# A change to a kernel

A Trainium2 kernel in Tile for eight cores. Each change is traced through the code before it is run; then its result is given, and at the end why.

## The inputs

From the reference program:

~~~python
D_MODEL = 1024
BATCH = 1
SEQ = 512
DEPTH = 1
DEC_BATCH = 1
DEC_SEQ = 1024
PAST_LEN = 128
GRID_W = 64
HEAD_DIM = 64
N_Q_HEADS = 8
N_KV_HEADS = 2
Q_PER_KV = N_Q_HEADS // N_KV_HEADS
ATTN_WIDTH = N_Q_HEADS * HEAD_DIM
KV_WIDTH = N_KV_HEADS * HEAD_DIM
POOL_WINDOWS = (2, 4, 8, 16)
N_POOL_GROUPS = len(POOL_WINDOWS)
POOL_WIDTH = D_MODEL - ATTN_WIDTH
POOL_GROUP_DIM = POOL_WIDTH // N_POOL_GROUPS
MIX_WIDTH = ATTN_WIDTH + POOL_WIDTH
IN_WIDTH = ATTN_WIDTH + 2 * KV_WIDTH + POOL_WIDTH
D_FF = 4 * D_MODEL
Q_BLOCK = 128
ROPE_THETA = 10000.0
EPS = 1e-6
kernel_name = "hymba_attn_pool_encoder"
_drawn_inputs = setup_float32
def setup_float32(seed: int = 0) -> dict:
    key = jax.random.key(0)
    ks = jax.random.split(key, 13)
    f32 = jnp.float32
    def nrm(k, shape, scale):
        return jax.random.normal(k, shape, f32) * scale
    return {
        "x_prompt": nrm(ks[0], (BATCH, SEQ, D_MODEL), 1.0),
        "x_sample": nrm(ks[1], (DEC_BATCH, DEC_SEQ, D_MODEL), 1.0),
        "norm1_g": 1.0 + nrm(ks[2], (DEPTH, D_MODEL), 0.05),
        "w_in": nrm(ks[3], (DEPTH, D_MODEL, IN_WIDTH), D_MODEL ** -0.5),
        "q_norm_g": 1.0 + nrm(ks[4], (DEPTH, HEAD_DIM), 0.05),
        "k_norm_g": 1.0 + nrm(ks[5], (DEPTH, HEAD_DIM), 0.05),
        "w_pool": nrm(ks[6], (DEPTH, N_POOL_GROUPS, POOL_GROUP_DIM, POOL_GROUP_DIM), POOL_GROUP_DIM ** -0.5),
        "pool_scale": 1.0 + nrm(ks[7], (DEPTH, POOL_WIDTH), 0.1),
        "w_out": nrm(ks[8], (DEPTH, MIX_WIDTH, D_MODEL), MIX_WIDTH ** -0.5),
        "norm2_g": 1.0 + nrm(ks[9], (DEPTH, D_MODEL), 0.05),
        "w_up": nrm(ks[10], (DEPTH, D_MODEL, D_FF), D_MODEL ** -0.5),
        "w_down": nrm(ks[11], (DEPTH, D_FF, D_MODEL), D_FF ** -0.5),
    }
def setup_float32(seed=0):
    import zlib
    import numpy as np
    out = dict(_drawn_inputs(seed))
    spreads = {}
    factors = {'q_norm_g': 8.0, 'k_norm_g': 8.0}
    for name, (base, spread) in spreads.items():
        noise = np.random.default_rng([zlib.crc32(name.encode()), seed]).standard_normal(out[name].shape)
        drawn = base * np.exp(spread * noise) if base else spread * noise
        out[name] = __import__('jax').numpy.asarray(drawn.astype(out[name].dtype))
    for name, factor in factors.items():
        out[name] = (out[name] * factor).astype(out[name].dtype)
    return out
def setup_inputs():
    return {k: jnp.asarray(v).astype(jnp.bfloat16) for k, v in setup_float32(0).items()}
~~~

## The kernel

This version passes the check below. Lines that stand in the diff are not repeated here, as marked.

~~~python
import numpy as np
import concourse.bass as bass
from concourse import mybir
BF = mybir.dt.bfloat16
FH = mybir.dt.float16
F32 = mybir.dt.float32
AF = mybir.ActivationFunctionType
OP = mybir.AluOpType
AX = mybir.AxisListType
NC = 8
EPS = 1e-6
GROUP = [list(range(NC))]
def input_shard_spec():
    return {}
def _rope_tables():
    inv = 10000.0 ** (-np.arange(16, dtype=np.float64) / 16)
    def cs(tokens):
        ang = np.stack([(tokens // 64)[:, None] * inv, (tokens % 64)[:, None] * inv], 1)
        c, s = np.cos(ang), np.sin(ang)
        cc = np.stack([c, c], 2).reshape(len(tokens), 64)
        ss = np.stack([-s, s], 2).reshape(len(tokens), 64)
        return np.concatenate([cc, ss], 1)
    t = np.zeros((NC, 128, 256), np.float16)
    for r in range(NC):
        t[r, :, :128] = cs(128 * r + np.arange(128))
        b = cs(64 * r + np.arange(64))
        t[r, :, 128:] = np.concatenate([b, b], 0)
    return t
def _pool_tables():
    t = np.zeros((NC, 128, 4 * 128 + 4 * 192), np.float16)
    for r in range(NC):
        for g, w in enumerate((2, 4, 8, 16)):
            def coef(S, tok, s):
                lo = min(max(tok - w // 2, 0), S)
                hi = min(max(tok - w // 2 + w, 0), S)
                return (1.0 / (hi - lo) if lo <= s < hi else 0.0) - (1.0 if s == tok else 0.0)
            for i in range(128):
                tok = 128 * r + i
                for a in range(128):
                    t[r, a, g * 128 + i] = coef(1024, tok, 128 * r + a)
                for a in range(8):
                    if r > 0:
                        t[r, 80 + a, 512 + g * 192 + i] = coef(1024, tok, 128 * r - 8 + a)
                    if r < NC - 1:
                        t[r, 88 + a, 512 + g * 192 + i] = coef(1024, tok, 128 * r + 128 + a)
            for i in range(64):
                tok = 64 * r + i
                for a in range(64):
                    t[r, a, 512 + g * 192 + 128 + i] = coef(512, tok, 64 * r + a)
                for a in range(8):
                    if r > 0:
                        t[r, 64 + a, 512 + g * 192 + 128 + i] = coef(512, tok, 64 * r - 8 + a)
                    if r < NC - 1:
                        t[r, 72 + a, 512 + g * 192 + 128 + i] = coef(512, tok, 64 * r + 64 + a)
    return t
def kernel(tc, ins, outs):
    nc = tc.nc
    xp, xs = ins["x_prompt"], ins["x_sample"]
    w_in, w_out, w_up, w_down = (ins[k] for k in ("w_in", "w_out", "w_up", "w_down"))
    rope_d = nc.inline_tensor(_rope_tables(), name="rope_tab")
    pool_d = nc.inline_tensor(_pool_tables(), name="pool_tab")
    with tc.sbuf_pool(name="sb", bufs=1) as sb, tc.psum_pool(name="ps", bufs=2) as pp:
        cur = {}
        def at(region, shape, dt, name):
            base, limit, pos = cur[region]
            n = 1
            for s in shape[1:]:
                n *= s
            n *= 4 if dt == F32 else 2
            n = (n + 31) // 32 * 32
            assert pos + n <= limit, (region, name, pos + n - limit)
            cur[region][2] = pos + n
            return sb.tile(shape, dt, name=name, offset=base + pos)
        def region(name, base, limit):
            cur[name] = [base, limit, 0]
        region("win", 0, 20480)
        region("wout", 20480, 16384)
        region("wup", 36864, 65536)
        region("wdn", 102400, 65536)
        region("main", 167936, 44800)
        region("pt", 0, 20480)
        region("late", 0, 20480)
# ... lines 83 to 90 stand in the diff
        wu = [at("wup", [128, 8, 1024], BF, f"wu{c}") for c in range(4)]
        wd = [[at("wdn", [128, 8, 512], BF, f"wd{c}_{n}") for n in range(2)] for c in range(3)]
        xA = at("early", [128, 1024], BF, "xA")
        xB = at("early", [96, 1024], BF, "xB")
        xg = at("early", [128, 8, 224], BF, "xg")
        sq = at("early", [128, 512], F32, "sq")
        sqk = [at("early", [128, 128], FH, f"sqk{i}") for i in range(2)]
        t1 = at("early", [128, 512], FH, "t1")
        t2 = at("early", [128, 512], FH, "t2")
        qn = at("early", [128, 512], FH, "qn")
        rows = at("main", [20, 128], BF, "rows")
        ident = at("main", [128, 128], BF, "ident")
        identh = at("main", [128, 128], FH, "identh")
        identf = at("main", [128, 128], F32, "identf")
        comb = at("main", [128, 128], F32, "comb")
        rope = at("main", [128, 2, 2, 64], FH, "rope")
        ropeq = at("main", [128, 2, 2, 64], FH, "ropeq")
        ropek = at("main", [128, 2, 2, 64], FH, "ropek")
        zz = at("main", [128, 512], BF, "zz")
        gqk = at("main", [128, 2, 64], BF, "gqk")
        ptab = at("main", [128, 1280], FH, "ptab")
        cols = at("main", [128, 20], F32, "cols")
        st = at("main", [128, 64], F32, "st")
        rsq = at("main", [128, 64], F32, "rsq")
        xT = at("main", [128, 8, 192], BF, "xT")
        vA = at("main", [128, 130], BF, "vA")
        vB = at("main", [64, 130], BF, "vB")
# ... lines 118 to 123 stand in the diff
        qaA = at("main", [128, 8, 65], FH, "qaA")
        qaB = at("main", [128, 4, 65], FH, "qaB")
        QTA = at("main", [128, 8, 128], FH, "QTA")
        QTB = at("main", [128, 4, 128], FH, "QTB")
        QT2A = at("main", [128, 8, 128], FH, "QT2A")
        QT2B = at("main", [128, 4, 128], FH, "QT2B")
        pm = at("main", [128, 16], F32, "pm")
        uA = at("main", [128, 512], BF, "uA")
        uB = at("main", [96, 512], BF, "uB")
        dT = at("main", [128, 4, 192], BF, "dT")
        wp = at("main", [128, 4, 128], BF, "wp")
        mixT = at("main", [128, 8, 192], BF, "mixT")
        aA = at("main", [128, 8, 64], BF, "aA")
# ... lines 137 to 159 stand in the diff
        nc.scalar.dma_start(out=xB[80:88, :], in_=xs[0, bass.ds(prv * 128 + 120, 8), :])
        nc.scalar.dma_start(out=xB[88:96, :], in_=xs[0, bass.ds(nxt * 128, 8), :])
# ... lines 162 to 195 stand in the diff
            nc.vector.tensor_tensor(xg[:, hf * 4:hf * 4 + 4, 0:128], tpA[:, hf * 4:hf * 4 + 4, :],
                                    g1[:, hf * 4:hf * 4 + 4].unsqueeze(2).to_broadcast([128, 4, 128]), OP.mult)
# ... lines 198 to 213 stand in the diff
            for ab in range(2):
                eng.tensor_tensor(dst[:, ab, 0, :], rope[:, ab, 0, :], g, OP.mult)
# ... lines 216 to 268 stand in the diff
            nc.tensor.transpose(tpk[:, g, 128:192], kfB[:, g * 64:(g + 1) * 64], identh[0:64, 0:64])
# ... lines 270 to 280 stand in the diff
        nc.sync.dma_start(out=wo[:], in_=wov)
        wuv = w_up[0].rearrange("(k p) f -> p k f", p=128)
# ... lines 283 to 352 stand in the diff
            nc.gpsimd.tensor_copy(KTB[0:65, kv], KT[0:65, kv, :, 128:192].rearrange("p r (k i) -> p k r i", i=16))
        class Grp:
            pass
        def mk(isA, gi):
            G = Grp()
            G.isA, G.gi, G.nM = isA, gi, 4 if isA else 2
            G.nS = 2 if isA else 1
            kv = gi // 2 if isA else gi
            qa, QT1, QT2 = (qaA, QTA, QT2A) if isA else (qaB, QTB, QT2B)
            b = gi * 2
            def M(i):
                s1 = pp.tile([128, 512], F32, name="s1", tag="s1")
                if isA:
                    h, half = b + i // 2, i % 2
                    nc.tensor.matmul(s1[:], QT1[:, h, :], KT[:, kv, half * 4:(half + 1) * 4, 0:128], start=True, stop=True)
                    nc.vector.tensor_reduce(pm[:, h * 2 + half:h * 2 + half + 1], s1[:], AX.X, OP.max)
                    if i == 3:
                        nc.vector.tensor_reduce(qa[:, b:b + 2, 64], pm[:, gi * 4:gi * 4 + 4].rearrange("p (h t) -> p h t", t=2),
                                                AX.X, OP.max, negate=True)
                else:
                    nc.tensor.matmul(s1[:], QT1[:, b + i, :], KT[:, kv, :, 128:192], start=True, stop=True)
                    nc.vector.tensor_reduce(qa[:, b + i, 64:65], s1[:], AX.X, OP.max, negate=True)
            def TQ():
                tq = pp.tile([65, 2, 128], FH, name="tq", tag="m")
                for hh in range(2):
                    nc.tensor.transpose(tq[:, hh, :], qa[:, b + hh, :], identh[:])
                nc.scalar.copy(QT2[0:65, b:b + 2, :], tq[:])
            def S2(c):
                rhs = QT2[:, b:b + 2, :]
                s2 = pp.tile([128, 4, 256], F32, name="s2", tag="s2")
                for i in range(4):
                    lhs = KT[:, kv, c * 4 + i, 0:128] if isA else KTB[:, kv, i].rearrange("p r i -> p (r i)")
                    nc.tensor.matmul(s2[:, i, :], lhs, rhs, start=True, stop=True)
                dst = ptA[:, gi, c * 4:(c + 1) * 4, :] if isA else ptB[:, gi]
                nc.scalar.activation(dst, s2[:], AF.Exp)
            def PV():
                o = pp.tile([128, 130], F32, name="o", tag="m")
                n = 8 if isA else 4
                pt, V = (ptA, VA) if isA else (ptB, VB)
                for kt in range(n):
                    for hh in range(2):
                        nc.tensor.matmul(o[:, hh * 65:(hh + 1) * 65], pt[:, gi, kt, hh * 128:(hh + 1) * 128],
                                         V[:, kt, kv * 65:(kv + 1) * 65], start=kt == 0 and hh == 0, stop=kt == n - 1,
                                         skip_group_check=True)
                ov = o[:].rearrange("p (h d) -> p h d", d=65)
                c0 = 32 + 2 * gi if isA else 40 + 2 * gi
                rc = st[:, c0:c0 + 2]
                nc.vector.reciprocal(rc, ov[:, :, 64])
                a = aA if isA else aB
                nc.vector.tensor_tensor(a[:, b:b + 2, :], ov[:, :, 0:64], rc.unsqueeze(2).to_broadcast([128, 2, 64]), OP.mult)
            def TA():
                ta = pp.tile([128, 128], BF, name="ta", tag="m")
                a = aA if isA else aB
                nc.tensor.transpose(ta[:], a[:, b:b + 2, :].rearrange("p h d -> p (h d)"), ident[:])
                if isA:
                    nc.scalar.copy(mixT[:, gi, 0:128], ta[:])
                else:
# ... lines 410 to 416 stand in the diff
        xos = [None, None]
        def xo_part(half, ms, first=False, last=False):
            if first:
                if half == 0:
                    ts = [pp.tile([128, 2, 192], F32, name=f"xo{i}", tag="s1") for i in range(2)]
                    xos[0] = [ts[0][:, 0, :], ts[0][:, 1, :], ts[1][:, 0, :], ts[1][:, 1, :]]
                else:
                    t = pp.tile([128, 2, 512], F32, name="xo2", tag="s2")
                    xos[1] = [t[:, i // 2, (i % 2) * 192:(i % 2 + 1) * 192] for i in range(4)]
            for i in range(4):
                k = half * 4 + i
                for m in ms:
                    nc.tensor.matmul(xos[half][i], wo[:, m, k * 128:(k + 1) * 128], mixT[:, m, :],
                                     start=m == 4 and i % 2 == 0, stop=m == 3, skip_group_check=True)
                if last:
                    nc.vector.tensor_tensor(x1T[:, k, :], xos[half][i], xT[:, k, :], OP.add)
                    nc.vector.tensor_scalar(h2[:, k, :], x1T[:, k, :], g2[:, k:k + 1], None, OP.mult)
        for g in range(NG + 2):
            G = groups[g] if g < NG else None
            P1 = groups[g - 1] if 0 <= g - 1 < NG else None
# ... lines 437 to 442 stand in the diff
            if P2:
                P2.PV()
            if g == NG:
# ... lines 446 to 459 stand in the diff
        xo_part(1, (4, 5, 6, 7, 0, 1, 2, 3), first=True, last=True)
        x1A = at("late", [128, 1024], BF, "x1A")
        x1B = at("late", [128, 512], BF, "x1B")
        rl = [at("late", [128, 2, 384], F32, f"rl{i}") for i in range(2)]
        rT = at("rt", [128, 32, 192], BF, "rT")
        GA = [at("gath", [128, 8, 512], BF, f"GA{i}") for i in range(2)]
        GB = [at("gath", [128, 8, 256], BF, f"GB{i}") for i in range(2)]
        for t in range(8):
            up = pp.tile([128, 2, 512], F32, name="up", tag="s2")
            for kk, i in [(kk, i) for kk in range(2) for i in range(4)] if t == 0 else [(kk, i) for i in range(4) for kk in range(2)]:
                j = t * 4 + i
                for k in range(kk * 4, kk * 4 + 4):
                    nc.tensor.matmul(up[:, i // 2, (i % 2) * 192:(i % 2 + 1) * 192],
                                     wu[j // 8][:, k, (j % 8) * 128:(j % 8 + 1) * 128], h2[:, k, :],
                                     start=k == 0 and i % 2 == 0, stop=k == 7, skip_group_check=True)
            r = rl[t % 2]
            nc.scalar.activation(r[:], up[:, :, 0:384], AF.Relu)
            nc.vector.tensor_tensor(rT[:, t * 4:(t + 1) * 4, :].rearrange("p (a b) t -> p a (b t)", a=2), r[:], r[:], OP.mult)
            if t == 0:
                tA = pp.tile([128, 8, 128], BF, name="tA", tag="m")
                for k in range(8):
                    nc.tensor.transpose(tA[:, k, :], x1T[:, k, 0:128], ident[:])
                nc.scalar.copy(x1A[:], tA[:].rearrange("p k d -> p (k d)"))
                tB = pp.tile([128, 4, 128], BF, name="tB", tag="m")
                for k in range(8):
                    nc.tensor.transpose(tB[(k // 4) * 64:(k // 4) * 64 + 64, k % 4, :], x1T[:, k, 128:192], ident[:])
                nc.scalar.copy(x1B[:], tB[:].rearrange("p k d -> p (k d)"))
            if t == 1:
                nc.scalar.activation(yA[0][:], x1A[:, 0:512], AF.Square, accum_out=st[:, 20:21])
                nc.scalar.activation(yA[1][:], x1A[:, 512:1024], AF.Square, accum_out=st[:, 21:22])
                nc.scalar.activation(yA[0][:], x1B[:], AF.Square, accum_out=st[:, 22:23])
                sb_ps = pp.tile([128, 1], F32, name="sb_ps", tag="m")
                nc.tensor.matmul(sb_ps[:], comb[:], st[:, 22:23], start=True, stop=True)
                nc.vector.tensor_tensor(st[:, 24:25], st[:, 20:21], st[:, 21:22], OP.add)
                nc.vector.tensor_copy(st[:, 25:26], sb_ps[:])
                nc.vector.tensor_scalar(st[:, 24:26], st[:, 24:26], 1.0 / 1024, EPS, OP.mult, OP.add)
                nc.vector.reciprocal(st[:, 26:28], st[:, 24:26])
        s2A, s2B = st[:, 26:27], st[:, 27:28]
        out_p, out_s = outs[0], outs[1]
        with tc.collective(replica_groups=GROUP, shared_outs=[GA[0][:], GA[1][:], GB[0][:], GB[1][:]], sems=4) as cc:
            sems = cc.sems
            for n in range(2):
                dn = pp.tile([128, 512], F32, name="dn", tag="s1")
                for j in range(32):
                    nc.tensor.matmul(dn[:], rT[:, j, 0:128], wd[j // 8][n][:, j % 8, :],
                                     start=j == 0, stop=j == 31)
                nc.vector.scalar_tensor_tensor(yA[n][:], dn[:], s2A, x1A[:, n * 512:(n + 1) * 512], OP.mult, OP.add)
                inc = cc.remote_dma_broadcast_einops(GA[n][:], yA[n][:], remote_sem=sems[n], repeat="R p f -> S p R f")
                cc.wait_inc(sems[n], inc, acquire=[GA[n][:]])
                nc.sync.dma_start(out=out_s[0].rearrange("(r p) d -> p r d", p=128)[:, :, n * 512:(n + 1) * 512], in_=GA[n][:])
            for n in range(2):
                dn = pp.tile([128, 256], F32, name="dnb", tag="m")
                for j in range(32):
                    for hf in range(2):
                        nc.tensor.matmul(dn[hf * 64:(hf + 1) * 64, :], rT[:, j, 128:192],
                                         wd[j // 8][hf][:, j % 8, n * 256:(n + 1) * 256],
                                         start=j == 0, stop=j == 31)
                nc.vector.scalar_tensor_tensor(yB[n][:], dn[:], s2B, x1B[:, n * 256:(n + 1) * 256], OP.mult, OP.add)
                inc = cc.remote_dma_broadcast_einops(GB[n][:], yB[n][:], remote_sem=sems[2 + n], repeat="R p f -> S p R f")
                cc.wait_inc(sems[2 + n], inc, acquire=[GB[n][:]])
                for hf in range(2):
                    dst = out_p[0].rearrange("(r p) d -> p r d", p=64)[:, :, hf * 512 + n * 256:hf * 512 + (n + 1) * 256]
                    (nc.sync if hf == 0 else nc.scalar).dma_start(out=dst, in_=GB[n][hf * 64:(hf + 1) * 64])
        sched.__exit__(None, None, None)
~~~

## The check

Each version is built for the chip and then run in the instruction-level simulator with its race detector on. The run must end, and the outputs must be finite and agree with the reference within bounds. A version can fail by a data race, a semaphore race, a deadlock, NaN or inf, wrong values, a read of memory that it has not written, or a refusal by the build. The simulator fills memory that was never written with NaN and refuses most reads of bytes that still belong to an earlier tile. Tile gives a tile its slot at its first write; tiles of one tag take their slots in the order in which the code first writes them, while other ready work may be reordered; a deadlock over slots is found when the kernel is built.

## Change 1, to the kernel above

~~~diff
--- before.py
+++ after.py
@@ -83,8 +83,7 @@
         region("rt", 20480, 16384)
         region("gath", 36864, 65536)
         region("early", 102400 + 49152, 16384)
-        wi_k = at("win", [128, 8, 128], BF, "wi_k")
-        wi_v = at("win", [128, 8, 128], BF, "wi_v")
+        wi_kv = at("win", [128, 8, 256], BF, "wi_kv")
         wi_q = at("win", [128, 8, 512], BF, "wi_q")
         wi_u = at("win", [128, 8, 512], BF, "wi_u")
         wo = at("wout", [128, 8, 1024], BF, "wo")
@@ -118,6 +117,7 @@
         VA = at("main", [128, 8, 130], BF, "VA")
         VB = at("main", [128, 4, 130], BF, "VB")
         kf = at("main", [128, 128], FH, "kf")
+        kf2 = at("main", [64, 128], FH, "kf2")
         kts = at("main", [64, 2, 192], FH, "kts")
         KT = at("main", [128, 2, 8, 192], FH, "KT")
         KTB = at("main", [128, 2, 4, 8, 16], FH, "KTB")
@@ -137,23 +137,26 @@
         aB = at("main", [128, 4, 64], BF, "aB")
         yA = [at("main", [128, 512], BF, f"yA{i}") for i in range(2)]
         yB = [at("main", [128, 256], BF, f"yB{i}") for i in range(2)]
-        sched = tc.manual_schedule(engines={mybir.EngineType.PE, mybir.EngineType.Activation, mybir.EngineType.DVE, mybir.EngineType.Pool})
+        sched = tc.manual_schedule()
         sched.__enter__()
         nc.scalar.preload_act_table_set("natural_log_exp_and_others")
         sp = nc.sync.partition_id()
         sa = nc.scalar.partition_id()
         prv, nxt = (sa + 7) % 8, (sa + 1) % 8
         wiv = w_in[0].rearrange("(k p) c -> p k c", p=128)
+        nc.vector.memset(zz[:], 0.0)
+        nc.vector.memset(identf[:], 1.0)
         nc.gpsimd.dma_start(out=rows[0:8, :], in_=ins["norm1_g"][0].rearrange("(k p) -> k p", p=128))
+        nc.gpsimd.affine_select(identf[:], identf[:], pattern=[[-1, 128]], compare_op=OP.is_equal,
+                                fill=0.0, base=0, channel_multiplier=1)
         nc.gpsimd.dma_start(out=gqk[:, 1, :], in_=ins["k_norm_g"][0:1, :].to_broadcast([128, 64]))
         nc.gpsimd.dma_start(out=gqk[:, 0, :], in_=ins["q_norm_g"][0:1, :].to_broadcast([128, 64]))
         nc.gpsimd.dma_start(out=rows[8:16, :], in_=ins["norm2_g"][0].rearrange("(k p) -> k p", p=128))
         nc.gpsimd.dma_start(out=rows[16:20, :], in_=ins["pool_scale"][0].rearrange("(k p) -> k p", p=128))
         nc.sync.dma_start(out=xA[:], in_=xs[0, bass.ds(sp * 128, 128), :])
         nc.scalar.dma_start(out=xB[0:64, :], in_=xp[0, bass.ds(sa * 64, 64), :])
-        nc.sync.dma_start(out=wi_k[:], in_=wiv[:, :, 512:640])
+        nc.sync.dma_start(out=wi_kv[:], in_=wiv[:, :, 512:768])
         nc.sync.dma_start(out=rope[:].rearrange("p a b c -> p (a b c)"), in_=rope_d[bass.ds(sp, 1), :, :].rearrange("o p c -> (o p) c"))
-        nc.sync.dma_start(out=wi_v[:], in_=wiv[:, :, 640:768])
         nc.sync.dma_start(out=wi_q[:], in_=wiv[:, :, 0:512])
         nc.scalar.dma_start(out=xB[64:72, :], in_=xp[0, bass.ds(prv * 64 + 56, 8), :])
         nc.scalar.dma_start(out=xB[72:80, :], in_=xp[0, bass.ds(nxt * 64, 8), :])
@@ -162,34 +165,31 @@
         nc.sync.dma_start(out=wi_u[:], in_=wiv[:, :, 768:1280])
         nc.sync.dma_start(out=ptab[:], in_=pool_d[bass.ds(sp, 1), :, :].rearrange("o p c -> (o p) c"))
         nc.sync.dma_start(out=wp[:], in_=ins["w_pool"][0].rearrange("g c e -> c g e"))
-        nc.vector.memset(zz[:], 0.0)
-        nc.vector.memset(identf[:], 1.0)
-        nc.gpsimd.affine_select(identf[:], identf[:], pattern=[[-1, 128]], compare_op=OP.is_equal,
-                                fill=0.0, base=0, channel_multiplier=1)
         nc.vector.tensor_copy(ident[:], identf[:])
         nc.vector.tensor_copy(identh[:], identf[:])
+        nc.vector.memset(st[:], 1.0)
+        nc.gpsimd.memset(KT[64:128].rearrange("p a r t -> p (a r t)").bitcast(F32), 0.0)
+        nc.gpsimd.memset(KT[64:65].rearrange("p a r t -> p (a r t)").bitcast(F32), float(np.array([1.0, 1.0], np.float16).view(np.float32)[0]))
         nc.gpsimd.tensor_tensor(comb[:, 0:64], identf[:, 0:64], identf[:, 64:128], OP.add)
         nc.gpsimd.tensor_copy(comb[:, 64:128], comb[:, 0:64])
-        nc.gpsimd.memset(KT[64:128], 0.0)
-        nc.gpsimd.memset(KT[64:65], 1.0)
-        nc.gpsimd.memset(KTB[64:128], 0.0)
         nc.gpsimd.memset(vA[:], 1.0)
         nc.gpsimd.memset(vB[:], 1.0)
-        nc.gpsimd.memset(QTA[64:128], 0.0)
-        nc.gpsimd.memset(QTB[64:128], 0.0)
-        nc.gpsimd.memset(QT2A[64:128], 0.0)
-        nc.gpsimd.memset(QT2B[64:128], 0.0)
         warm = pp.tile([128, 512], F32, name="warm", tag="s1")
-        for _ in range(8):
-            nc.tensor.matmul(warm[:], zz[:, 0:128], zz[:], start=True, stop=True)
-        tpA = pp.tile([128, 8, 128], BF, name="tpA", tag="m")
-        for k in range(8):
-            nc.tensor.transpose(tpA[:, k, :], xA[:, k * 128:(k + 1) * 128], ident[:])
-        tpB = pp.tile([128, 8, 96], BF, name="tpB", tag="m")
-        for k in range(8):
-            nc.tensor.transpose(tpB[:, k, 0:64], xB[0:64, k * 128:(k + 1) * 128], ident[0:64, 0:64])
+        def warmup(n):
+            for _ in range(n):
+                nc.tensor.matmul(warm[:], zz[:, 0:128], zz[:], start=True, stop=True)
+        warmup(8)
         tpc = pp.tile([128, 20], BF, name="tpc", tag="s1")
         nc.tensor.transpose(tpc[:, 0:8], rows[0:8, :], ident[0:8, 0:8])
+        tpA = pp.tile([128, 8, 128], BF, name="tpA", tag="m")
+        for k in range(8):
+            nc.tensor.transpose(tpA[:, k, :], xA[:, k * 128:(k + 1) * 128], ident[:])
+        tpBc = pp.tile([128, 800], BF, name="tpB", tag="m")
+        tpB = tpBc[:, 0:768].rearrange("p (k t) -> p k t", t=96)
+        tpc2 = tpBc[:, 768:788]
+        for k in range(8):
+            nc.tensor.transpose(tpB[:, k, 0:64], xB[0:64, k * 128:(k + 1) * 128], ident[0:64, 0:64])
+        warmup(4)
         nc.vector.tensor_copy(cols[:, 0:8], tpc[:, 0:8])
         g1, g2, psc = cols[:, 0:8], cols[:, 8:16], cols[:, 16:20]
         for hf in range(2):
@@ -198,16 +198,15 @@
         nc.vector.tensor_tensor(xg[:, :, 128:192], tpB[:, :, 0:64], g1.unsqueeze(2).to_broadcast([128, 8, 64]), OP.mult)
         def stats(i, lo, n, src):
             nc.scalar.activation(sq[lo:lo + n, :].bitcast(BF), src, AF.Square, accum_out=st[lo:lo + n, i:i + 1])
-        def eps_of(i, lo, n):
-            nc.vector.tensor_scalar(st[lo:n, 2 + i:3 + i], st[lo:n, i:i + 1], EPS / 1024, EPS * EPS, OP.mult, OP.add)
-            nc.vector.tensor_scalar(st[lo:n, 6 + i:7 + i], st[lo:n, i:i + 1], 1.0 / 1024, EPS, OP.mult, OP.add)
-        def rstd_of(i, lo, n):
-            nc.scalar.activation(st[lo:n, 8 + i:9 + i], st[lo:n, 6 + i:7 + i], AF.Ln)
-            nc.scalar.activation(st[lo:n, 4 + i:5 + i], st[lo:n, 8 + i:9 + i], AF.Exp, scale=-0.5)
+        def eps_of(i, w, lo, hi):
+            nc.vector.tensor_scalar(st[lo:hi, 2 + i:2 + i + w], st[lo:hi, i:i + w], EPS / 1024, EPS * EPS, OP.mult, OP.add)
+            nc.vector.tensor_scalar(st[lo:hi, 6 + i:6 + i + w], st[lo:hi, i:i + w], 1.0 / 1024, EPS, OP.mult, OP.add)
+        def rstd_of(i, w, lo, hi):
+            nc.scalar.activation(st[lo:hi, 8 + i:8 + i + w], st[lo:hi, 6 + i:6 + i + w], AF.Ln)
+            nc.scalar.activation(st[lo:hi, 4 + i:4 + i + w], st[lo:hi, 8 + i:8 + i + w], AF.Exp, scale=-0.5)
         stats(0, 0, 128, xA[:])
         stats(1, 0, 64, xB[0:64, :])
-        eps_of(0, 0, 128)
-        eps_of(1, 0, 64)
+        eps_of(0, 2, 0, 128)
         def fold_tables(i, dst, eng):
             g = gqk[:, i, :]
             gsw = g.rearrange("p (a b c) -> p a b c", b=2, c=16)[:, :, ::-1, :]
@@ -216,53 +215,57 @@
                 eng.tensor_tensor(
                     dst[:, ab, 1, :].rearrange("p (a b c) -> p a b c", b=2, c=16),
                     rope[:, ab, 1, :].rearrange("p (a b c) -> p a b c", b=2, c=16), gsw, OP.mult)
-        fold_tables(1, ropek, nc.vector)
+        fold_tables(1, ropek, nc.gpsimd)
+        nc.gpsimd.tensor_scalar(gqk[:, 0, :], gqk[:, 0, :], 0.125, None, OP.mult)
+        fold_tables(0, ropeq, nc.gpsimd)
         def rs_chain(src, n, heads, epscol, s, base):
             nc.scalar.activation(s, src, AF.Square)
             nc.vector.tensor_reduce(rsq[0:n, base:base + heads], s.rearrange("p (h d) -> p h d", d=64), AX.X, OP.add)
             nc.scalar.activation(rsq[0:n, base + 8:base + 8 + heads], rsq[0:n, base:base + heads], AF.Ln,
                                  scale=1.0 / 64, bias=st[0:n, epscol:epscol + 1])
             nc.scalar.activation(rsq[0:n, base:base + heads], rsq[0:n, base + 8:base + 8 + heads], AF.Exp, scale=-0.5)
-        def rope_chain(src, n, heads, tab, dst, base):
+        def rope_chain(src, n, heads, tab, dst, base, off):
             w = heads * 64
             def v3(t):
-                return t[0:n, 0:w].rearrange("p (h d) -> p h d", d=64)
+                return t[0:n, off:off + w].rearrange("p (h d) -> p h d", d=64)
             nc.vector.tensor_tensor(v3(qn), src.rearrange("p (h d) -> p h d", d=64),
                                     rsq[0:n, base:base + heads].unsqueeze(2).to_broadcast([n, heads, 64]), OP.mult)
             C = tab[0:n, 0, :].unsqueeze(1).to_broadcast([n, heads, 64])
             S = tab[0:n, 1, :].unsqueeze(1).to_broadcast([n, heads, 64])
-            swp = qn[0:n, 0:w].rearrange("p (a b c) -> p a b c", b=2, c=16)[:, :, ::-1, :]
-            nc.vector.tensor_copy(t2[0:n, 0:w].rearrange("p (a b c) -> p a b c", b=2, c=16), swp)
+            swp = qn[0:n, off:off + w].rearrange("p (a b c) -> p a b c", b=2, c=16)[:, :, ::-1, :]
+            nc.vector.tensor_copy(t2[0:n, off:off + w].rearrange("p (a b c) -> p a b c", b=2, c=16), swp)
             nc.vector.tensor_tensor(v3(t1), v3(qn), C, OP.mult)
             nc.vector.tensor_tensor(v3(t2), v3(t2), S, OP.mult)
             nc.vector.tensor_tensor(dst, v3(t1), v3(t2), OP.add)
         kA = pp.tile([128, 128], F32, name="kA", tag="s1")
         for k in range(8):
-            nc.tensor.matmul(kA[:], xg[:, k, 0:128], wi_k[:, k, :], start=k == 0, stop=k == 7)
+            nc.tensor.matmul(kA[:], xg[:, k, 0:128], wi_kv[:, k, 0:128], start=k == 0, stop=k == 7)
         kB = pp.tile([64, 128], F32, name="kB", tag="s1")
         for k in range(8):
-            nc.tensor.matmul(kB[:], xg[:, k, 128:192], wi_k[:, k, :], start=k == 0, stop=k == 7)
+            nc.tensor.matmul(kB[:], xg[:, k, 128:192], wi_kv[:, k, 0:128], start=k == 0, stop=k == 7)
         vps = pp.tile([128, 2, 512], F32, name="vps", tag="s2")
         for k in range(8):
-            nc.tensor.matmul(vps[:, 0, 0:128], xg[:, k, 0:128], wi_v[:, k, :], start=k == 0, stop=k == 7)
-        for k in range(8):
-            nc.tensor.matmul(vps[0:64, 1, 0:128], xg[:, k, 128:192], wi_v[:, k, :], start=k == 0, stop=k == 7)
+            nc.tensor.matmul(vps[:, 0, 0:128], xg[:, k, 0:128], wi_kv[:, k, 128:256], start=k == 0, stop=k == 7)
+        for k in range(8):
+            nc.tensor.matmul(vps[0:64, 1, 0:128], xg[:, k, 128:192], wi_kv[:, k, 128:256], start=k == 0, stop=k == 7)
         rs_chain(kA[:], 128, 2, 2, sqk[0][:], 0)
         rs_chain(kB[:], 64, 2, 3, sqk[1][0:64, :], 16)
-        rope_chain(kA[:], 128, 2, ropek[:, 0], kf[0:128, :].rearrange("p (h d) -> p h d", d=64), 0)
-        kfB = t1[0:64, 256:384]
-        rope_chain(kB[:], 64, 2, ropek[:, 1], kfB.rearrange("p (h d) -> p h d", d=64), 16)
-        rstd_of(0, 0, 128)
-        rstd_of(1, 0, 64)
+        rope_chain(kA[:], 128, 2, ropek[:, 0], kf[0:128, :].rearrange("p (h d) -> p h d", d=64), 0, 0)
+        kfB = kf2[0:64, :]
+        rope_chain(kB[:], 64, 2, ropek[:, 1], kfB.rearrange("p (h d) -> p h d", d=64), 16, 128)
+        rstd_of(0, 2, 0, 128)
         nc.scalar.activation(vA[:].rearrange("p (g d) -> p g d", d=65)[:, :, 0:64],
                              vps[:, 0, 0:128].rearrange("p (g d) -> p g d", d=64), AF.Copy, scale=st[:, 4:5])
         nc.scalar.activation(vB[:].rearrange("p (g d) -> p g d", d=65)[:, :, 0:64],
                              vps[0:64, 1, 0:128].rearrange("p (g d) -> p g d", d=64), AF.Copy, scale=st[0:64, 5:6])
+        nc.scalar.copy(xT[:, :, 0:128], tpA[:])
+        nc.tensor.transpose(tpc2, rows[:], ident[0:20, 0:20])
+        for k in range(8):
+            nc.tensor.transpose(tpB[:, k, 64:96], xB[64:96, k * 128:(k + 1) * 128], ident[64:96, 64:96])
         qps = pp.tile([128, 2, 512], F32, name="qps", tag="s2")
         for k in range(8):
             nc.tensor.matmul(qps[:, 0, :], xg[:, k, 0:128], wi_q[:, k, :], start=k == 0, stop=k == 7)
-        nc.scalar.copy(xT[:, :, 0:128], tpA[:])
-        tpk = pp.tile([64, 2, 192], FH, name="tpk", tag="m")
+        tpk = pp.tile([64, 2, 192], FH, name="tpk", tag="s1")
         for g in range(2):
             nc.tensor.transpose(tpk[:, g, 0:128], kf[:, g * 64:(g + 1) * 64], identh[:])
         for g in range(2):
@@ -270,11 +273,16 @@
         nc.vector.tensor_copy(kts[:], tpk[:])
         with tc.collective(replica_groups=GROUP, shared_outs=[KT[0:64], VA[:], VB[:]], sems=2) as cc:
             rk, rv = cc.sems
-            n1 = cc.remote_dma_broadcast_einops(KT[0:64], kts[:], remote_sem=rk, repeat="R p f -> S p R f".replace("p f", "p a f").replace("p R f", "p a R f"))
+            n1 = cc.remote_dma_broadcast_einops(KT[0:64], kts[:], remote_sem=rk, repeat="R p a f -> S p a R f")
             n2 = cc.remote_dma_broadcast_einops(VA[:], vA[:], remote_sem=rv, repeat="R p f -> S p R f")
             n2 += cc.remote_dma_broadcast_einops(VB[:], vB[:], remote_sem=rv, repeat="R (k i) f -> S (R i) k f",
                                                  sizes=dict(i=16, k=4))
             nc.gpsimd.memset(wo[:, 0, 0:1], 0.0)
+            nc.gpsimd.memset(QTA[64:128].rearrange("p a b -> p (a b)").bitcast(F32), 0.0)
+            nc.gpsimd.memset(QT2A[64:128].rearrange("p a b -> p (a b)").bitcast(F32), 0.0)
+            nc.gpsimd.memset(QTB[64:128].rearrange("p a b -> p (a b)").bitcast(F32), 0.0)
+            nc.gpsimd.memset(QT2B[64:128].rearrange("p a b -> p (a b)").bitcast(F32), 0.0)
+            nc.gpsimd.memset(KTB[64:128].rearrange("p a k r i -> p (a k r i)").bitcast(F32), 0.0)
             cc.wait_inc(rk, n1, acquire=[KT[0:64]])
             cc.wait_inc(rv, n2, acquire=[VA[:], VB[:]])
         wov = w_out[0].rearrange("(k p) c -> p k c", p=128)
@@ -283,70 +291,65 @@
         wdv = w_down[0].rearrange("(c j p) d -> c p j d", j=8, p=128)
         for c in range(4):
             nc.sync.dma_start(out=wu[c][:], in_=wuv[:, :, c * 1024:(c + 1) * 1024])
+        for n in range(2):
+            for c in range(3):
+                nc.sync.dma_start(out=wd[c][n][:], in_=wdv[c][:, :, n * 512:(n + 1) * 512])
         for k in range(8):
             wq = wi_q[:, k, :].rearrange("p (a b) -> p a b", a=2)
             nc.tensor.matmul(qps[0:64, 1, 0:256], xg[:, k, 128:192], wq[:, :, 0:128], start=k == 0, stop=k == 7)
             nc.tensor.matmul(qps[64:128, 1, 0:256], xg[:, k, 128:192], wq[:, :, 128:256], start=k == 0, stop=k == 7)
-        for k in range(8):
-            nc.tensor.transpose(tpB[:, k, 64:96], xB[64:96, k * 128:(k + 1) * 128], ident[64:96, 64:96])
-        tpc2 = pp.tile([128, 32], BF, name="tpc2", tag="m")
-        nc.tensor.transpose(tpc2[:, 0:20], rows[:], ident[0:20, 0:20])
-        nc.vector.tensor_scalar(gqk[:, 0, :], gqk[:, 0, :], 0.125, None, OP.mult)
-        fold_tables(0, ropeq, nc.vector)
-        nc.vector.tensor_copy(st[64:128, 10:11], st[0:64, 3:4])
-        nc.vector.tensor_copy(st[0:64, 10:11], st[0:64, 3:4])
-        rs_chain(qps[:, 0, :], 128, 8, 2, sq[:], 32)
-        nc.vector.tensor_tensor(xg[:, :, 192:224], tpB[:, :, 64:96], g1.unsqueeze(2).to_broadcast([128, 8, 32]), OP.mult)
-        nc.vector.tensor_copy(cols[:, 8:20], tpc2[:, 8:20])
-        rope_chain(qps[:, 0, :], 128, 8, ropeq[:, 0], qaA[:, :, 0:64], 32)
-        stats(1, 64, 32, xB[64:96, :])
-        rs_chain(qps[:, 1, 0:256], 128, 4, 10, sq[:, 0:256], 48)
-        eps_of(1, 64, 96)
-        rstd_of(1, 64, 96)
-        rope_chain(qps[:, 1, 0:256], 128, 4, ropeq[:, 1], qaB[:, :, 0:64], 48)
-        nc.scalar.copy(xT[:, :, 128:192], tpB[:, :, 0:64])
         ups = pp.tile([128, 2, 512], F32, name="ups", tag="s2")
         for k in range(8):
             nc.tensor.matmul(ups[:, 0, :], xg[:, k, 0:128], wi_u[:, k, :], start=k == 0, stop=k == 7)
+        for hf in range(2):
+            rs_chain(qps[:, 0, hf * 256:hf * 256 + 256], 128, 4, 2, sq[:, hf * 256:hf * 256 + 256], 32 + 4 * hf)
+        for hf in range(2):
+            rope_chain(qps[:, 0, hf * 256:hf * 256 + 256], 128, 4, ropeq[:, 0], qaA[:, hf * 4:hf * 4 + 4, 0:64], 32 + 4 * hf, hf * 256)
+            tqA = pp.tile([64, 4, 128], FH, name="tqA", tag="m")
+            for h in range(4):
+                nc.tensor.transpose(tqA[:, h, :], qaA[:, hf * 4 + h, 0:64], identh[:])
+            nc.scalar.copy(QTA[0:64, hf * 4:hf * 4 + 4], tqA[:])
         nc.scalar.activation(uA[:], ups[:, 0, :], AF.Copy, scale=st[:, 4:5])
-        tqA = pp.tile([64, 8, 128], FH, name="tqA", tag="m")
-        for h in range(8):
-            nc.tensor.transpose(tqA[:, h, :], qaA[:, h, 0:64], identh[:])
-        nc.scalar.copy(QTA[0:64], tqA[:])
-        for k in range(8):
-            nc.tensor.matmul(ups[0:96, 1, :], xg[:, k, 128:224], wi_u[:, k, :], start=k == 0, stop=k == 7)
-        tqB = pp.tile([64, 8, 128], FH, name="tqB", tag="m")
-        for j in range(4):
-            nc.tensor.transpose(tqB[:, j, :], qaB[:, j, 0:64], identh[:])
-        nc.scalar.copy(QTB[0:64], tqB[:, 0:4, :])
-        nc.scalar.activation(uB[:], ups[0:96, 1, :], AF.Copy, scale=st[0:96, 5:6])
-        dps = [pp.tile([128, 2, 192], F32, name=f"dps{i}", tag="s1") for i in range(2)]
-        for i in range(2):
+        def u_halo():
+            nc.vector.tensor_tensor(xg[:, :, 192:224], tpB[:, :, 64:96], g1.unsqueeze(2).to_broadcast([128, 8, 32]), OP.mult)
+            nc.vector.tensor_copy(cols[:, 8:20], tpc2[:, 8:20])
+            nc.vector.tensor_copy(st[64:128, 10:11], st[0:64, 3:4])
+            nc.vector.tensor_copy(st[0:64, 10:11], st[0:64, 3:4])
+            stats(1, 64, 32, xB[64:96, :])
+            eps_of(1, 1, 64, 96)
+            rstd_of(1, 1, 64, 96)
+        def qB_chain():
+            rs_chain(qps[:, 1, 0:256], 128, 4, 10, sq[:, 0:256], 48)
+            rope_chain(qps[:, 1, 0:256], 128, 4, ropeq[:, 1], qaB[:, :, 0:64], 48, 0)
+        def uB_mm():
+            for k in range(8):
+                nc.tensor.matmul(ups[0:96, 1, :], xg[:, k, 128:224], wi_u[:, k, :], start=k == 0, stop=k == 7)
+            nc.scalar.copy(xT[:, :, 128:192], tpB[:, :, 0:64])
+            nc.scalar.activation(uB[:], ups[0:96, 1, :], AF.Copy, scale=st[0:96, 5:6])
+        def qB_T():
+            tqB = pp.tile([64, 8, 128], FH, name="tqB", tag="m")
+            for j in range(4):
+                nc.tensor.transpose(tqB[:, j, :], qaB[:, j, 0:64], identh[:])
+            nc.scalar.copy(QTB[0:64], tqB[:, 0:4, :])
+        def pool_d1(i):
+            dps = pp.tile([128, 2, 192], F32, name=f"dps{i}", tag="m")
             for gg in range(2):
                 g = i * 2 + gg
-                nc.tensor.matmul(dps[i][:, gg, 0:128], uA[:, g * 128:(g + 1) * 128], ptab[:, g * 128:(g + 1) * 128],
+                nc.tensor.matmul(dps[:, gg, 0:128], uA[:, g * 128:(g + 1) * 128], ptab[:, g * 128:(g + 1) * 128],
                                  start=gg == 0, stop=False, skip_group_check=True)
-        for i in range(2):
+                nc.tensor.matmul(dps[:, gg, :], uB[:, g * 128:(g + 1) * 128], ptab[0:96, 512 + g * 192:512 + (g + 1) * 192],
+                                 start=False, stop=True, skip_group_check=True)
+            nc.scalar.copy(dT[:, i * 2:i * 2 + 2, :], dps[:])
+        def pool_d2(i):
+            zps = pp.tile([128, 2, 192], F32, name=f"zps{i}", tag="m")
             for gg in range(2):
                 g = i * 2 + gg
-                nc.tensor.matmul(dps[i][:, gg, :], uB[:, g * 128:(g + 1) * 128], ptab[0:96, 512 + g * 192:512 + (g + 1) * 192],
-                                 start=False, stop=True, skip_group_check=True)
-            (nc.scalar.copy if i == 0 else nc.vector.tensor_copy)(dT[:, i * 2:i * 2 + 2, :], dps[i][:])
-        zps = [pp.tile([128, 2, 192], F32, name=f"zps{i}", tag="s1") for i in range(2)]
-        for i in range(2):
-            for gg in range(2):
-                g = i * 2 + gg
-                nc.tensor.matmul(zps[i][:, gg, :], wp[:, g, :], dT[:, g, :], start=gg == 0, stop=True, skip_group_check=True)
-            for gg in range(2):
-                g = i * 2 + gg
-                if i == 0:
-                    nc.scalar.activation(mixT[:, 4 + g, :], zps[i][:, gg, :], AF.Copy, scale=psc[:, g:g + 1])
-                else:
-                    nc.vector.tensor_scalar(mixT[:, 4 + g, :], zps[i][:, gg, :], psc[:, g:g + 1], None, OP.mult)
+                nc.tensor.matmul(zps[:, gg, :], wp[:, g, :], dT[:, g, :], start=gg == 0, stop=True, skip_group_check=True)
+            nc.vector.tensor_tensor(mixT[:, 4 + i * 2:6 + i * 2, :], zps[:],
+                                    psc[:, i * 2:i * 2 + 2].unsqueeze(2).to_broadcast([128, 2, 192]), OP.mult)
         wd.append([sb.tile([128, 8, 512], BF, name=f"wd3_{n}", offset=102400 + 49152 + 8192 * n) for n in range(2)])
         for n in range(2):
-            for c in range(4):
-                nc.sync.dma_start(out=wd[c][n][:], in_=wdv[c][:, :, n * 512:(n + 1) * 512])
+            nc.sync.dma_start(out=wd[3][n][:], in_=wdv[3][:, :, n * 512:(n + 1) * 512])
         ptA = at("pt", [128, 4, 8, 256], BF, "ptA")
         ptB = at("pt", [128, 2, 4, 256], BF, "ptB")
         for kv in range(2):
@@ -410,7 +413,7 @@
                     nc.scalar.copy(mixT[:, b:b + 2, 128:192], ta[:].rearrange("p (g t) -> p g t", g=2))
             G.M, G.TQ, G.S2, G.PV, G.TA = M, TQ, S2, PV, TA
             return G
-        groups = [mk(False, 0)] + [mk(True, i) for i in range(4)] + [mk(False, 1)]
+        groups = [mk(True, i) for i in range(4)] + [mk(False, i) for i in range(2)]
         NG = len(groups)
         x1T = at("late", [128, 8, 192], BF, "x1T")
         h2 = at("late", [128, 8, 192], BF, "h2")
@@ -437,6 +440,8 @@
             P2 = groups[g - 2] if 0 <= g - 2 < NG else None
             if G:
                 G.M(0)
+                if g == 0:
+                    u_halo()
                 G.M(1)
             if P1:
                 P1.TQ()
@@ -446,14 +451,23 @@
                 xo_part(0, (4, 5, 6, 7), first=True)
             if G and G.nM > 2:
                 G.M(2)
+            if g == 0:
+                uB_mm()
             if P1:
                 P1.S2(0)
             if G and G.nM > 2:
                 G.M(3)
+            if g == 1:
+                qB_chain()
             if P2:
                 P2.TA()
             if P1 and P1.nS > 1:
                 P1.S2(1)
+            if g == 1:
+                qB_T()
+            if g in (2, 3):
+                pool_d1(g - 2)
+                pool_d2(g - 2)
             if g == NG:
                 xo_part(0, (0, 1))
         xo_part(0, (2, 3), last=True)
~~~

### Trace

1. The hunks in order.
 - `wi_k`, `wi_v` merge into `wi_kv` [128,8,256].
 - `kf2` [64,128] is added in "main".
 - `manual_schedule()` loses its engine set; the `identf` setup moves up; one DMA loads columns 512:768.
 - `memset(st[:], 1.0)` is added; `KT` memsets go through a float32 bitcast; the `KTB`, `QTA`, `QTB`, `QT2A`, `QT2B` memsets leave.
 - `tpc` moves up, `tpc2` becomes columns 768:788 of `tpBc`, and a second `warmup(4)` is added.
 - `eps_of`/`rstd_of` take a width; `fold_tables` moves to GpSimd; `rope_chain` gains `off`; `kfB` becomes `kf2`; `tpk` moves to tag "s1".
 - The removed memsets return inside the collective.
 - `wd[0..2]` loads move up; the q chain is split in halves; `u_halo`, `qB_chain`, `uB_mm`, `qB_T`, `pool_d1`, `pool_d2` become functions called in the group loop.
 - Groups are reordered to A0..A3, B0, B1.

2. Space in "main". Through `kf` the running sum is 14816, `kf2` 15072, `kts` 15840, `KT` 21984, `KTB` 24032, `QT2B` 31776, `uB` 33888, `mixT` 39520, `aB` 41056, `yA` 43104, `yB` 44128. The limit is 44800. "win" is 4096+8192+8192 = 20480, exactly full as before.

3. Are the bitcast fills right? `KT[64:128]` is 3072 fp16 per partition, hence 1536 words. The fill for row 64 is the word 0x3C003C00, two fp16 ones, exact in fp32. The order zero-then-one stays. Views of `QTA` (1024 elements), `QTB` (512) and `KTB` (1024) are even in length. All are GpSimd writes to SBUF, which are legal.

4. Do the moved memsets precede their readers? `QTA[64:128]` is first read by `M(0)` at g=0, after the collective block in the text; `KTB[0:65]` is copied on GpSimd later, so row 64 gets the ones after the zeros. Tile tracks both orders. The rewritten `repeat` equals the result of the old replaces.

5. `st` columns. `eps_of(0, 2, 0, 128)` reads 0:2 on 128 partitions; column 1 on 64:128 is not yet a statistic, but the new memset put 1.0 there. Writes go to 2:4 and 6:8, then `rstd_of` to 8:10 and 4:6. `u_halo` copies column 3 into column 10, then rewrites rows 64:96 of columns 1, 3, 7, 9, 5. Could `accum_out` add to the 1.0? The old kernel had no printed fill of `st`, and a read of memory that it has not written would have come out if it added; it overwrites. `uB_mm` reads `st[0:96, 5:6]`: rows 0:64 from the first pass, 64:96 from the second.

6. Rope offsets. k halves use columns 0:128 and 128:256; q halves 0:256 and 256:512; qB 0:256. `rsq` bases 32 and 36 use 32:36, 40:44 and 36:40, 44:48; base 48 uses 48:52, 56:60. Nothing collides. The folding on GpSimd touches only SBUF, and `gqk[:, 0]` is scaled before `fold_tables(0, ...)`.

7. `tpBc` is 1600 bytes, one bank; `tpc2` starts at byte 1536 with 20 elements, aligned and even, so the transpose pairing rule in the Trainium skill's PSUM page holds. `warm` is rewritten by PE only and never read. `cols[:, 8:20]` comes from `tpc2[:, 8:20]`, all 20 rows transposed.

8. Slots of tag "m". `tpA` is freed by the `xT` copy; `tpBc` lives until `uB_mm`. `tqA` twice: the first takes the slot of `tpA`, the second needs the first `tqA` released by its ACT copy, which is earlier. Would strict rotation force the second onto `tpBc`? Slots come from a free pool. The old code agrees: `tpc2` was fourth after `tpA`, `tpB`, `tpk`, and rotation there would have waited for the `tpB` copy on ACT, behind an Ln that needed a DVE reduce behind the `tpc2` copy. That version built, so rotation is excluded.

9. Tag "s2": `vps`, `qps`, `ups`. `ups` takes the slot of `vps`. At g=0 `uB_mm` evacuates `ups`. At g=1 `S2(0)` takes that slot while `qps` still waits for `qB_chain`; `qB_chain` then follows, and `S2(1)` takes whichever slot frees. Every wait points to an earlier instruction. Tag "s1": `kA` and `kB` take the slots of `warm` and `tpc`, `tpk` follows `kA`; all their readers are earlier.

10. ptA lies over "win". Its first write is Exp at g=1; the last read of `wi_u` is `uB_mm` at g=0. Closed by that order.

11. `wd3_0` and `wd3_1` lie over "early" (bytes 0 to 16384 there: `xB` at 2048, `xg` 4096, `sq` 7680, `t1` 10240 onward). Their DMA is written before the loop, yet `u_halo` now writes `xg[:, :, 192:224]` and reads `xB`, and `qB_chain` uses `sq`, `qn`, `t1`, `t2` at g=1. Does the load overwrite live data? A tile's release depends on all its accessors, and those tiles took their bytes earlier, so the DMA must wait until `qB_chain` ends. Does that wait close a cycle? Queue SP holds it; the loads of `wo`, `wu`, `wd[0..2]`, `ptab`, `wp` are all ahead, and the printed loop puts nothing on SP. `wd[3]` is read only in the last phase. No engine in g=0 or g=1 waits for SP behind it. With SP under `manual_schedule()` this is safe if the order is kept per engine; a single global order would stall, which the printed lines do not show.

12. Loop order. g=0 DVE: reduce, `u_halo`, reduce; `eps_of` waits only for `stats` on ACT. `QTB` is ready at g=1, used by B0 at g=4. `pool_d1/d2` at g=2,3 read `uA`, `uB` from before; the start flag on gg==0 clears the bank, gg==1 finds clear bits and overwrites, the `uB` part adds. `mixT` 4..7 is complete by g=3. At g=6 `P2` is B0, whose `TA` precedes `xo_part(0, (0, 1))`; A0 and A1 finished at g=2,3. B1 finishes at g=7 before `(2, 3)`.

13. Line 470 onward is untouched; lines 446 to 459 appear in the diff.

14. Forecast: no certain fault was found. The riskiest access is the `wd[3]` load over `xg`, `sq`, `t1`, closed by the release that depends on all accessors together with the empty SP queue behind it. What remains is a build-time slot deadlock there; a pass is the likelier result.

Verdict before the run: it passes the check (chance of passing: 77 in 100).

### Result

The version failed with a data race.

~~~text
concourse.bass_interp.WorkerRaceCondition: Worker process crashed during simulation: 1 (exit code 1), 2 (exit code 1), 3 (exit code 1), 4 (exit code 1), 5 (exit code 1), 6 (exit code 1), 7 (exit code 1), 8 (exit code 1)
Worker 1 raised bass_rust.PsumBankConflict: PSUM bank conflict (core 0): PE WRITE(tpB_221) and the earlier PE WRITE(tpB_221) both use PSUM bank 3, partitions 0-31, and nothing orders them: the earlier instruction is PE instruction #124 and engine PE is only synchronized with PE instructions through #58. PSUM collision: two Tensor Engine matmuls from different row tiles (stationary operands at SBUF partitions 0 and 64, tiling mode 32x128) write the same PSUM bank quadrant (partitions 0-127 and 0-127) without ordering. The PE array runs different row tiles of one tiling mode concurrently; on trn [cut]
Prior Instruction I-309 :  PE Matmult out=[dt.bfloat16@tpB_221_set+768:[[800, 128], [1, 20]]] in=[dt.bfloat16@ident_124_set:[[128, 20], [1, 20]], dt.bfloat16@rows_123_set:[[128, 20], [1, 128]]] start_tensor_calc=True stop_tensor_calc=True is_transpose=True tile_size=(32, 128) tile_position=(0, 0) ldweights=False  layer=timed_kernel
Current Instruction I-310 :  PE Matmult out=[dt.bfloat16@tpB_221_set+64:[[800, 128], [1, 32]]] in=[dt.bfloat16@ident_124_set+8256:[[128, 32], [1, 32]], dt.bfloat16@xB_115_set+65536:[[1024, 32], [1, 128]]] start_tensor_calc=True stop_tensor_calc=True is_transpose=True tile_size=(32, 128) tile_position=(64, 0) ldweights=False  layer=timed_kernel
Prior Instruction Traceback:
File "kernel.py", line 262, in kernel
nc.tensor.transpose(tpc2, rows[:], ident[0:20, 0:20])
~~~

## Trying a fix

The message, cut at its end, names two PE writes to tpB_221 in bank 3. I-309 transposes `rows`, 20 partitions from 0: mode 32x128, tile position (0, 0). I-310 transposes `xB[64:96]` for k = 0: same mode, position (64, 0). PE is synchronized only through #58, while the earlier write is #124. Queue order does not keep different row tiles apart. The change set this off by making `tpc2` columns 768:788 of `tpBc`; before, it was a separate tile. Disjoint columns do not help, since they share the bank. The repair must give `tpc2` another bank. Both "m" slots may be taken there, by `tpA` and `tpB`; an "s1" tile after `tpk` can use `kB`'s slot, with `cols` copied out at once. The 64-row `tpB` transposes use another mode and precede `xg`; no other printed pair repeats the slip.

~~~diff
--- before.py
+++ after.py
@@ -185,7 +185,5 @@
         for k in range(8):
             nc.tensor.transpose(tpA[:, k, :], xA[:, k * 128:(k + 1) * 128], ident[:])
-        tpBc = pp.tile([128, 800], BF, name="tpB", tag="m")
-        tpB = tpBc[:, 0:768].rearrange("p (k t) -> p k t", t=96)
-        tpc2 = tpBc[:, 768:788]
+        tpB = pp.tile([128, 8, 96], BF, name="tpB", tag="m")
         for k in range(8):
             nc.tensor.transpose(tpB[:, k, 0:64], xB[0:64, k * 128:(k + 1) * 128], ident[0:64, 0:64])
@@ -260,5 +258,4 @@
                              vps[0:64, 1, 0:128].rearrange("p (g d) -> p g d", d=64), AF.Copy, scale=st[0:64, 5:6])
         nc.scalar.copy(xT[:, :, 0:128], tpA[:])
-        nc.tensor.transpose(tpc2, rows[:], ident[0:20, 0:20])
         for k in range(8):
             nc.tensor.transpose(tpB[:, k, 64:96], xB[64:96, k * 128:(k + 1) * 128], ident[64:96, 64:96])
@@ -272,4 +269,7 @@
             nc.tensor.transpose(tpk[:, g, 128:192], kfB[:, g * 64:(g + 1) * 64], identh[0:64, 0:64])
         nc.vector.tensor_copy(kts[:], tpk[:])
+        tpc2 = pp.tile([128, 32], BF, name="tpc2", tag="s1")
+        nc.tensor.transpose(tpc2[:, 0:20], rows[:], ident[0:20, 0:20])
+        nc.vector.tensor_copy(cols[:, 8:20], tpc2[:, 8:20])
         with tc.collective(replica_groups=GROUP, shared_outs=[KT[0:64], VA[:], VB[:]], sems=2) as cc:
             rk, rv = cc.sems
@@ -313,5 +313,4 @@
         def u_halo():
             nc.vector.tensor_tensor(xg[:, :, 192:224], tpB[:, :, 64:96], g1.unsqueeze(2).to_broadcast([128, 8, 32]), OP.mult)
-            nc.vector.tensor_copy(cols[:, 8:20], tpc2[:, 8:20])
             nc.vector.tensor_copy(st[64:128, 10:11], st[0:64, 3:4])
             nc.vector.tensor_copy(st[0:64, 10:11], st[0:64, 3:4])
~~~

`tpc2` and `tpB` are live together in different slots, so the two row tiles no longer share a bank. The added "s1" tile waits only for `kA` or `kB`, whose last readers stand earlier, and its DVE copy precedes `M(0)`, so no slot cycle appears. PSUM stays at two "s1" slots. `cols[:, 8:20]` is filled before `g2` and `psc` are read. The main risk is a hidden fault around the late `wd[3]` load or the group loop. Chance of passing: 72 in 100.

The patched version passed the check.

The run confirms that a separate bank for `tpc2` ends the conflict, and the check found no second fault; the version was not run on a chip. Another bank is not the only possible repair, as the try put it: a wait for the completion of the earlier write before the later one would also meet the rule. The patch cures the fault. It gives up the packing of `tpc2` into `tpBc`, moves its transpose behind `tpk` and moves the `cols` copy up from `u_halo` to right after that transpose. An "m" tile written after the `xT` copy would likely serve too, in the slot of `tpA`, if `cols` were copied out before the first `tqA` needs that slot; no run tested that.

## Why change 1 failed

The deciding rule is stated by the message and by the Trainium skill's PSUM page: different row tiles of one tiling mode may not write one bank quadrant at once, and software must keep them apart. Before the change `tpc2` was its own `pp.tile`, live beside `tpB`, hence in another bank.

A chip would probably be harmed too: the PSUM page gives error 1004 for matmuls from different row tiles that write four or more fp32 columns each; that it holds for bf16 transposes is inferred. These write 10 and 16 words.

The trace in hindsight. Step 7 missed the fault by an omission. It noted that "`tpBc` is 1600 bytes, one bank", then closed on "aligned and even, so the transpose pairing rule in the Trainium skill's PSUM page holds". It tested byte alignment and coverage of `cols`, and did not ask whether two writers on one engine into one bank need a further check.

The printed operands showed what to compare: `rows[:]` starts at partition 0 with 20 rows, the following `xB[64:96, ...]` at partition 64 with 32 rows. Each fits a 32-row tile.

Step 14 therefore ranked the `wd[3]` load as the riskiest access and missed the new shared bank. The slot deadlock it kept open is not borne out: the patched version leaves that load and the number of "m" and "s2" tiles unchanged, adds one "s1" tile, and built and passed.

To carry over. When a change merges two small PSUM tiles into one bank, compare the start partitions and row counts of the stationary and moving operands of every TensorE write into it; disjoint columns and queue order do not separate different row tiles of one tiling mode.
